# A change to a kernel

A Trainium2 kernel in Tile for eight cores. Each change is traced through the code before it is run; then its result is given, and at the end why.

## The inputs

From the reference program:

~~~python
D_MODEL = 2048
BATCH = 1
SEQ = 256
DEPTH = 2
N_META = 16
EPS = 1e-6
ATT_HEADS = 8
QK_NOPE = 128
QK_ROPE = 64
V_DIM = 128
Q_LORA = 512
KV_LORA = 256
ROPE_THETA = 10000.0
Q_BLOCK = 128
ATT_WIDTH = ATT_HEADS * V_DIM
SSM_GROUP = 16
SSM_WIDTH = D_MODEL - ATT_WIDTH
SSM_GROUPS = SSM_WIDTH // SSM_GROUP
SSM_STATE = 64
DT_MIN = 1e-3
DT_MAX = 1e-1
MIX_WIDTH = ATT_WIDTH + SSM_WIDTH
IN_COLS = Q_LORA + KV_LORA + QK_ROPE + SSM_WIDTH
D_FF = 5632
N_EXPERTS = 8
TOP_K = 2
D_FF_EXPERT = 1408
N_DENSE = (DEPTH + 1) // 2
N_MOE = DEPTH // 2
kernel_name = "hybrid_mla_s5_moe_encoder"
F32 = jnp.float32
~~~

The reference program's inputs, by name, type and shape, before any split over the cores:

~~~text
x: bfloat16 [1, 256, 2048]
meta_tokens: bfloat16 [16, 2048]
mix_norm: bfloat16 [2, 2048]
w_in: bfloat16 [2, 2048, 1856]
q_norm: bfloat16 [2, 512]
w_uq: bfloat16 [2, 512, 1536]
kv_norm: bfloat16 [2, 256]
w_ukv: bfloat16 [2, 256, 2048]
ssm_lambda_re: bfloat16 [2, 2, 64, 64]
ssm_lambda_im: bfloat16 [2, 2, 64, 64]
ssm_log_step: bfloat16 [2, 2, 64]
ssm_b_re: bfloat16 [2, 2, 64, 64, 16]
ssm_b_im: bfloat16 [2, 2, 64, 64, 16]
ssm_c_re: bfloat16 [2, 2, 64, 16, 64]
ssm_c_im: bfloat16 [2, 2, 64, 16, 64]
ssm_d: bfloat16 [2, 1024]
ssm_w_glu: bfloat16 [2, 1024, 1024]
attn_out_norm: bfloat16 [2, 1024]
ssm_out_norm: bfloat16 [2, 1024]
w_out: bfloat16 [2, 2048, 2048]
ffn_norm: bfloat16 [2, 2048]
dense_w_gate: bfloat16 [1, 2048, 5632]
dense_w_up: bfloat16 [1, 2048, 5632]
dense_w_down: bfloat16 [1, 5632, 2048]
moe_router: bfloat16 [1, 2048, 8]
moe_w_gate: bfloat16 [1, 8, 2048, 1408]
moe_w_up: bfloat16 [1, 8, 2048, 1408]
moe_w_down: bfloat16 [1, 8, 1408, 2048]
final_norm: bfloat16 [2048]
~~~

## The kernel

This version passes the check below. Parts that the changes do not touch are left out, as marked.

~~~python
import math
import numpy as np
from concourse import mybir
import concourse.bass as bass
F16 = mybir.dt.float16
BF = mybir.dt.bfloat16
F32 = mybir.dt.float32
U16 = mybir.dt.uint16
ALU = mybir.AluOpType
AF = mybir.ActivationFunctionType
AX = mybir.AxisListType
L = 272
META = 16
EPS = 1e-6
G8 = [list(range(8))]
R1, R2, R3, S, P = 0, 45056, 90112, 114688, 136960
MAGIC = 12582912.0
TWO_PI = 6.283185
def input_shard_spec():
    c8 = ("core_a", "core_b", "hbm")
    return {
        "w_uq": (None, None, c8),
# ... lines 23 to 43 left out
def _rope_consts():
    inv = 10000.0 ** (-np.arange(0, 64, 2, dtype=np.float64) / 64)
    ang = inv[:, None] * np.arange(L, dtype=np.float64)[None, :]
    c, s = np.cos(ang), np.sin(ang)
    cs = np.concatenate([c, c, s, s], 0)
    cd = np.concatenate([c, c, c, c], 0)
    sd = np.concatenate([s, s, s, s], 0)
    return cs, cd, sd
def kernel(tc, ins, outs):
    nc = tc.nc
    out = outs[0]
    V, A, PE, GP, SP = nc.vector, nc.scalar, nc.tensor, nc.gpsimd, nc.sync
    pid = SP.partition_id()
    cs, cd, sd = _rope_consts()
    top = np.arange(128) < 64
    half = lambda a, b: np.where(top, a, b)
    phs = np.stack([half(.25, 0), half(.5, .25), half(.25, .5), half(.5, -.25)], 1)
    nE = np.stack([8 - np.arange(8), np.arange(8) + 1], 1)
    nF = np.stack([np.arange(8), 7 - np.arange(8)], 1)
    NT = np.stack([nE, nE, nF, nF]).reshape(1, -1).repeat(128, 0)
    NM = np.stack([nE, nF]).reshape(1, -1).repeat(128, 0)
# ... lines 65 to 70 left out
    c4 = np.concatenate([(kk_[:, None] < kk_[None, :]).astype(np.float16), np.ones((128, 128), np.float16), np.tile(kk_[None, :].astype(np.float16), (128, 1))], 1)
# ... lines 72 to 74 left out
    d_c2 = nc.inline_tensor(c2, name="k_c2")
    rows = np.arange(832)
    mk = np.stack([np.where(rows < 512, 1 / 512, 0), np.where((rows >= 512) & (rows < 768), 1 / 256, 0)], 1).astype(np.float32)
    d_mk = nc.inline_tensor(mk, name="k_mk")
    eye8 = np.zeros((8, 128, 8), np.float32)
# ... lines 80 to 92 left out
    with tc.manual_schedule(engines={mybir.EngineType.SP, mybir.EngineType.PE, mybir.EngineType.DVE, mybir.EngineType.Activation, mybir.EngineType.Pool}), tc.sbuf_pool(name="main", bufs=1) as pool, tc.psum_pool(name="ps", bufs=8) as pp:
        cnt = [0]
        def T(off, shape, dt, name):
            cnt[0] += 1
            return pool.tile(list(shape), dt, offset=off, name=f"{name}_{cnt[0]}", tag=f"{name}_{cnt[0]}")
        def PS():
            cnt[0] += 1
            return pp.tile([128, 512], F32, name="ps", tag="ps")
        def mm(o, l, r, st, sp):
            PE.matmul(o, lhsT=l, rhs=r, start=st, stop=sp)
        def warm(n):
            if not n:
                return
            wps = PS()
            for _ in range(n):
                mm(wps[:, :], I16[:], I16[:].unsqueeze(1).to_broadcast([128, 4, 128]), True, True)
        def xchg(dst, src, repeat=None, rearrange=None):
            with tc.collective(replica_groups=G8, shared_outs=[dst], sems=1) as cc:
                (recv,) = cc.sems
                inc = cc.remote_dma_broadcast_einops(dst.bitcast(U16), src.bitcast(U16), remote_sem=recv, repeat=repeat, rearrange=rearrange)
                cc.wait_inc(recv, inc, acquire=[dst])
        class Multi:
            def __init__(self, dsts):
                self.cm = tc.collective(replica_groups=G8, shared_outs=dsts, sems=len(dsts))
                self.cc = self.cm.__enter__()
                self.sems = list(self.cc.sems)
            def send(self, dst, src, **kw):
                sem = self.sems.pop(0)
                inc = self.cc.remote_dma_broadcast_einops(dst.bitcast(U16), src.bitcast(U16), remote_sem=sem, **kw)
                self.cc.wait_inc(sem, inc, acquire=[dst])
                if not self.sems:
                    self.cm.__exit__(None, None, None)
        def xchgs(items):
            with tc.collective(replica_groups=G8, shared_outs=[d for d, *_ in items], sems=len(items)) as cc:
                incs = []
                for sem, (d, prep, kw) in zip(cc.sems, items):
                    srcap = prep()
                    incs.append(cc.remote_dma_broadcast_einops(d.bitcast(U16), srcap.bitcast(U16), remote_sem=sem, **kw))
                for sem, inc, (d, *_) in zip(cc.sems, incs, items):
                    cc.wait_inc(sem, inc, acquire=[d])
        gdump = nc.dram_tensor("gdump", [16, 4], F16, kind="Internal")
        gcnt = [0]
        def gate(t):
            g = gcnt[0]
            gcnt[0] += 1
            SP.dma_start(out=gdump[g:g + 1, 0:2], in_=t)
        pof = [P + 57184]
        def small(shape, dt, name):
            n = int(np.prod(shape[1:])) * (4 if dt == F32 else 2)
            t = T(pof[0], shape, dt, name)
            pof[0] += (n + 31) // 32 * 32
            assert pof[0] <= 196608 - 512
            return t
# ... lines 146 to 152 left out
        XS = R2 + 28672
# ... lines 154 to 165 left out
        PH = C2[:, 0:4]
        NT4 = C2[:, 4:68].rearrange("p (tj d) -> p tj d", d=2)
        NM2 = C2[:, 68:100].rearrange("p (tj d) -> p tj d", d=2)
        RJ = C2[:, 100:135]
        SGN = C2[:, 135:136]
        HPI = C2[:, 136:137]
        MHALF = C2[:, 137:145]
        ident = C1[:, 0:128]
        CS = C1[:, 128:400]
        C3 = T(P + 1600, [128, 544], F32, "c3")
        COSD, SIND = C3[:, 0:272], C3[:, 272:544]
# ... lines 177 to 180 left out
        IBF = T(P + 4544, [128, 128], BF, "ibf")
# ... lines 182 to 186 left out
        H = T(P + 4800, [128, 2, L], F32, "h")
        smw = {}
        def load_win(l, part):
            w = smw.setdefault(l, {})
            if part == 0:
                w["win"] = T(S, [128, 16, 232], BF, "win")
            wi = ins["w_in"][l].rearrange("(k p) f -> p k f", p=128)
            for h in range(2):
                ks = slice(8 * h, 8 * h + 8)
                if part == 0:
                    SP.dma_start(out=w["win"][:, ks, 0:104], in_=wi[:, ks, bass.ds(pid * 104, 104)])
                else:
                    SP.dma_start(out=w["win"][:, ks, 104:232], in_=wi[:, ks, bass.ds(pid * 128 + 832, 128)])
        def load_small(l):
            w = smw.setdefault(l, {})
            w["wq"] = T(S + 17664, [128, 5, 256], BF, "wq")
            w["wkv"] = T(S + 20224, [128, 4, 256], BF, "wkv")
# ... lines 204 to 212 left out
        def load_glu(l):
            w = smw[l]
            w["wglu"] = T(S + 15616, [128, 8, 128], BF, "wglu")
            SP.dma_start(out=w["wglu"][:], in_=ins["ssm_w_glu"][l].rearrange("(k p) f -> p k f", p=128))
            w["wout"] = T(S + 7424, [128, 16, 256], BF, "wout")
            for h in range(4):
                SP.dma_start(out=w["wout"][:, 4 * h:4 * h + 4, :], in_=ins["w_out"][l, 512 * h:512 * h + 512].rearrange("(k p) f -> p k f", p=128))
        rawb = T(P + 36832, [64, 2, 1024], BF, "rawb")
        rawc = T(R3 + 14848, [64, 16, 2, 64], BF, "rawc")
        def load_raw(i):
            nm = ("ssm_b_re", "ssm_b_im", "ssm_c_re", "ssm_c_im")[i]
            r = slice(32 * (i % 2), 32 * (i % 2) + 32)
            for dup in range(2):
                if i < 2:
                    SP.dma_start(out=rawb[r, dup, :], in_=ins[nm].rearrange("l d g a b -> (l d g) (a b)"))
                else:
                    SP.dma_start(out=rawc[r, :, dup, :], in_=ins[nm].rearrange("l d g a b -> (l d g) a b"))
        gsc = nc.dram_tensor("gsc", [2, 832], BF, kind="Internal")
# ... lines 231 to 242 left out
        def load_w0(k0, k1):
            for k in range(k0, k1):
                ksl = slice(128 * k, 128 * k + 128)
                SP.dma_start(out=W0[k // 8][:, k % 8, 0:704], in_=ins["dense_w_gate"][0, ksl, :])
                SP.dma_start(out=W0[k // 8][:, k % 8, 768:1408], in_=ins["dense_w_up"][0, ksl, 0:640])
        def load_w0_tail():
            for h in range(2):
                SP.dma_start(out=W0[h][:, :, 704:768], in_=ins["dense_w_up"][0, 1024 * h:1024 * h + 1024, 640:704].rearrange("(k p) f -> p k f", p=128))
# ... lines 251 to 256 left out
        def load_prm():
            for l in range(2):
                SP.dma_start(out=prm_b[0:104, l, 0:1], in_=gsc[l, bass.ds(pid * 104, 104)].unsqueeze(1))
        def load_prm2():
            for l in range(2):
                SP.dma_start(out=prm_b[:, l, 1:2], in_=ins["attn_out_norm"][l].unsqueeze(1))
                SP.dma_start(out=prm_b[:, l, 2:3], in_=ins["ssm_out_norm"][l].unsqueeze(1))
                SP.dma_start(out=prm_b[:, l, 3:5], in_=ins["ffn_norm"][l].rearrange("(k p) -> p k", p=128))
                SP.dma_start(out=prm_b[:, l, 5:7], in_=ins["mix_norm"][l, bass.ds(pid * 256, 256)].rearrange("(k p) -> p k", p=128))
                SP.dma_start(out=dtT[:, l, :], in_=ins["ssm_d"][l].rearrange("(g c) -> c g", c=16))
        onec = small([128, 4], BF, "onec")
        GP.memset(onec[:, 0:1], 1.0 / 2048)
        GP.memset(onec[:, 1:2], 1.0 / 1024)
        xo = [T(R2 + 23040 + 512 * j, [128, 256], BF, "xo") for j in range(3)]
        selb = T(P + 50176, [128, 256], F16, "selb")
        self_ = T(P + 45728, [128, 256], F32, "self")
# ... lines 273 to 280 left out
        def load_rest0():
            SP.dma_start(out=xo[0][0:16, :], in_=ins["meta_tokens"][:, bass.ds(pid * 256, 256)])
            SP.dma_start(out=xo[0][16:128, :], in_=ins["x"][0, 0:112, bass.ds(pid * 256, 256)])
            SP.dma_start(out=xo[1][:, :], in_=ins["x"][0, 112:240, bass.ds(pid * 256, 256)])
            SP.dma_start(out=xo[2][0:16, :], in_=ins["x"][0, 240:256, bass.ds(pid * 256, 256)])
            load_glu(0)
            SP.dma_start(out=wr[:], in_=ins["moe_router"][0, bass.ds(pid * 256, 256), :].rearrange("(k p) e -> p k e", p=128))
            SP.dma_start(out=e8[:], in_=d_e8[bass.ds(pid * 128, 128), :])
            load_prm2()
            load_w0(4, 16)
            load_w0_tail()
        lamT = small([128, 2, 32], F32, "lamT")
        RAW = T(R2 + 24576, [128, 4, 16, 32], F16, "RAW")
        dtv = small([128, 32], F32, "dtv")
        def ssm_lam():
            ps = PS()
            V.tensor_copy(lamt[:, :, 1, :], lamt[:, :, 0, :])
            for i in range(2):
                mm(ps[:, 32 * i:32 * i + 32], lamt[:, i].rearrange("r a b -> r (a b)"), IBF[0:32, 0:32], True, True)
            V.tensor_copy(lamT[:].rearrange("p a b -> p (a b)"), ps[:, 0:64])
            A.activation(out=dtv[:], in_=ldt[:], func=AF.Exp)
        def ssm_raw(i):
            for h in range(2):
                ps = PS()
                for c8 in range(8):
                    c = 8 * h + c8
                    if i == 0:
                        src = rawb[:].rearrange("r u (p c) -> r c (u p)", c=16)[:, c, :]
                    else:
                        src = rawc[:, c].rearrange("r u p -> r (u p)")
                    mm(ps[:, 64 * c8:64 * c8 + 64], src, IBF[0:64, 0:64], True, True)
                A.copy(RAW[:, 2 * i:2 * i + 2, 8 * h:8 * h + 8, :], ps[:].rearrange("p (c i r) -> p i c r", c=8, i=2))
        def build_ssm(l, B0, B):
            sl = slice(16 * l, 16 * l + 16)
            n = [0]
            def sm():
                n[0] += 64
                assert n[0] <= 1536
                return T(B0 + n[0] - 64, [128, 16], F32, "bs")
            def tt(o, a, b, op):
                V.tensor_tensor(out=o, in0=a, in1=b, op=op)
            def fl2(t):
                return t.rearrange("p a b -> p (a b)")
            ZA = B0 + 1536
# ... lines 325 to 329 left out
            def nfrac(o, a, t):
                V.tensor_scalar(out=t, in0=a, scalar1=MAGIC, scalar2=None, op0=ALU.add)
                V.scalar_tensor_tensor(out=o, in0=t, scalar=MAGIC, in1=a, op0=ALU.subtract, op1=ALU.subtract)
# ... lines 333 to 363 left out
            COS = T(P + 15776, [128, 16, 35], F32, "COS")
            SIN = T(P + 18016, [128, 16, 35], F32, "SIN")
# ... lines 366 to 379 left out
            SE = GP
            def st(o, a, b, op):
                SE.tensor_tensor(out=o, in0=a, in1=b, op=op)
# ... lines 383 to 396 left out
            def pterm(o, ta, xa):
                tt(o, tT[:, ta].unsqueeze(2).to_broadcast(sh), xa.unsqueeze(1).to_broadcast(sh), ALU.mult)
            EG = T(ZA, [128, 8, 16, 16], F16, "EG")
            tmpb = T(ZA + 4096, [128, 8, 16, 16], F16, "tmpb")
            ET = T(P + 22496, [128, 16, 128], F16, "ET") if l else T(R3 + 14848, [128, 16, 192], F16, "ET")
            Fm = T(P + 26592, [128, 8, 16, 16], F16, "Fm")
            F2 = T(P + 30688, [128, 128, 16], F16, "F2")
            M = T(P + 34784, [128, 8, 128], F16, "M")
# ... lines 405 to 410 left out
            x2 = T(B0 + 13312, [128, 16, 16], F32, "x2")
            bc = lambda a: a.unsqueeze(1).to_broadcast([128, 16, 16])
            st(x1[:], Cre, bc(sre[:]), ALU.mult)
            st(x2[:], Cim, bc(sim[:]), ALU.mult)
# ... lines 415 to 445 left out
            KC = T(ZA, [128, 8, 240], F16, "KC")
# ... lines 447 to 483 left out
        def rs_tok(ms_src, n, name, eps=False):
            r = T(misc(n * 4), [128, n], F32, name)
            if eps:
                V.tensor_scalar(out=r[:], in0=ms_src, scalar1=EPS, scalar2=None, op0=ALU.add)
                ms_src = r[:]
            GP.tensor_tensor(out=r[:], in0=ms_src, in1=MHALF[:, 0:n], op=ALU.pow)
            return r
        mof = [0]
        def misc(nbytes):
            nb = (nbytes + 31) // 32 * 32
            if mof[0] + nb > 1024:
                mof[0] = 0
            o = P + 50688 + mof[0]
            mof[0] += nb
            return o
        def rows_of(dst, cols, tts, doff, scale=None):
            ps = PS()
            w = tts[-1][1] - tts[0][0]
            for j, (a, b) in enumerate(tts):
                a0 = a - tts[0][0]
                mm(ps[:, a0:a0 + b - a], cols[0:b - a, j:j + 1].to_broadcast([b - a, 128]), ident[0:b - a, 0:b - a], True, True)
            A.copy(dst, ps[:, 0:w])
            return ps
        def part_ss(sqs, col, tts, base):
            ps = PS()
            for j, (a, b) in enumerate(tts):
                for i, s in enumerate(sqs):
                    mm(ps[:, j:j + 1], s[:, a - base:a - base + 128], col, i == 0, i == len(sqs) - 1)
            return ps
        T0 = [(0, 128), (128, 256), (256, 272)]
        T1 = [(16, 144), (144, 272)]
        warm(8)
        ssm_lam()
        warm(5)
        B = {}
        bgen = build_ssm(0, R3, B)
        next(bgen)
        XT = T(P + 6976, [128, 16, L], BF, "xt0")
        win0 = smw[0]["win"]
        wg32 = T(R2 + 12288, [128, 16, 104], F32, "wg32")
        whi = T(R2 + 5312, [128, 16, 104], F16, "whi")
        wlo = T(R2 + 8640, [128, 16, 104], F16, "wlo")
        wu0 = T(R2 + 40960, [128, 16, 128], F16, "wu0")
        def xtr(k0, k1):
            for k in range(k0, k1):
                ps = PS()
                for j, (a, b) in enumerate(T0):
                    mm(ps[:, a:b], xt[j][0:b - a, 128 * k:128 * k + 128], IBF[0:b - a, 0:b - a], True, True)
                if k % 2 == 0:
                    V.tensor_copy(XT[:, k, :], ps[:, 0:L])
                else:
                    A.copy(XT[:, k, :], ps[:, 0:L])
        ss0 = small([128, 3], F32, "ss0")
        GP.memset(ss0[:], 0.0)
        junk = T(R2 + 18944, [128, 2048], BF, "junk")
        sq8 = T(R3 + 23552, [128, 1], F32, "sq8")
        sel8 = T(R3 + 23616, [128, 16], F32, "sel8")
        def ssq(j):
            a, b = T0[j]
            if j == 2:
                A.activation(out=junk[:, 0:256], in_=xq[:], func=AF.Square, scale=2048.0 ** -0.5, accum_out=sq8[:])
                return
            A.activation(out=junk[0:b - a, :], in_=xt[j][0:b - a, :], func=AF.Square, scale=2048.0 ** -0.5, accum_out=ss0[0:b - a, j:j + 1])
        def wfold(h):
            ks = slice(8 * h, 8 * h + 8)
            gbc = lambda n: gm0[:, ks].unsqueeze(2).to_broadcast([128, 8, n])
            GP.tensor_tensor(out=wg32[:, ks], in0=win0[:, ks, 0:104], in1=gbc(104), op=ALU.mult)
            GP.tensor_copy(whi[:, ks], wg32[:, ks])
        def ufold(h):
            ks = slice(8 * h, 8 * h + 8)
            gbc = lambda n: gm0[:, ks].unsqueeze(2).to_broadcast([128, 8, n])
            GP.tensor_tensor(out=wu0[:, ks], in0=win0[:, ks, 104:232], in1=gbc(128), op=ALU.mult)
        def wfold2(h):
            ks = slice(8 * h, 8 * h + 8)
            V.tensor_tensor(out=wlo[:, ks], in0=wg32[:, ks], in1=whi[:, ks], op=ALU.subtract)
# ... lines 559 to 572 left out
        V.tensor_copy(ss0[0:16, 2:3], ps[0:16, 0:1])
        warm(4)
        rh0t = rs_tok(ss0[:], 3, "rh0", True)
        wfold2(0)
        wfold2(1)
        ufold(0)
        ufold(1)
        def prep0():
            V.tensor_copy(mkb[0:104, :], mkf[0:104, :])
            V.tensor_copy(prm[:, :, 0:1], prm_b[:, :, 0:1])
        def own_h():
            for m in range(2):
                ps = PS()
                for j, (a, b) in enumerate(T0):
                    mm(ps[:, a:b], xo[j][0:b - a, 128 * m:128 * m + 128], IBF[0:b - a, 0:b - a], True, True)
                A.copy(H[:, m, :], ps[:, 0:L])
        def send_A(l, gcol, hsq, pre, mx, XGs, fill):
            mA = [T(P + 56064 + 544 * g, [128, L + 6 * g], F16, "mA") for g in range(2)]
            GP.memset(hsq[:, :, L:384], 0.0)
            for g in range(2):
                pre(g)
                V.tensor_scalar(out=mA[g][:, 0:L], in0=H[:, g, :], scalar1=prm[:, l, gcol + g:gcol + g + 1], scalar2=None, op0=ALU.mult)
                A.activation(out=hsq[:, g, 0:L], in_=H[:, g, :], func=AF.Square)
                if g == 0:
                    mx.send(XGs[0][:], mA[0][:], repeat="R p f -> S p R f")
            ps = part_ss([hsq[:, 0], hsq[:, 1]], onec[:, 0:1], T0, 0)
            V.tensor_scalar(out=mA[1][:, L:].bitcast(F32), in0=ps[:, 0:3], scalar1=EPS / 8, scalar2=None, op0=ALU.add)
            mx.send(XGs[1][:], mA[1][:], repeat="R p f -> S p R f")
            warm(fill)
        def recv_A(XGs):
            ms = T(misc(12), [128, 3], F32, "msA")
            V.tensor_reduce(out=ms[:], in_=XGs[1][:, :, L:].bitcast(F32).rearrange("p r c -> p c r"), axis=AX.X, op=ALU.add)
            return rs_tok(ms[:], 3, "rA")
        def a_tiles():
            return [T(P + 6976 + 4352 * g, [128, 8, L + 6 * g], F16, "XG") for g in range(2)]
        KE = [2 * i for i in range(8)] + [2 * i + 1 for i in range(8)]
        def mixer(l, get_x, rh, B, TA, W, loads, hooks):
            hk = lambda nm: hooks.get(nm, lambda: None)()
            q0 = 0 if l == 0 else META
            nq = L - q0
            tq = T0 if l == 0 else T1
            n3 = len(tq)
            XO = P + 6976
            nh = 1 if l else 2
            CW = nh * L
            psc, psu = PS(), PS()
            cws = [lambda k: W["win"][:, k, 0:104]] if l else [lambda k: whi[:, k, :], lambda k: wlo[:, k, :]]
            uw = (lambda k: W["win"][:, k, 104:232]) if l else (lambda k: wu0[:, k, :])
            Rh = T(TA + 22272, [128, L], F32, "Rh")
            KO = KE if l else list(range(16))
# ... lines 623 to 627 left out
            rows_of(Rh[:], rh(), T0, TA + 19104)
            hk("rows")
            for cw in cws[1:]:
                for k in range(16):
# ... lines 632 to 660 left out
            CG = T(P + 36832, [128, 8, L + 12], F16, "CG") if l else T(R2 + 28672, [128, 8, CW + 12], F16, "CG")
            xchg(CG[:], mC[:], repeat="R p f -> S p R f")
            loads(0, CG[0:1, 0, 0:2])
            for k in [] if l else KO[8:]:
                mm(psu[:, 0:L], uw(k), get_x(k), False, k == 15)
            hk("postC")
            def ssm():
                u16 = T(TA, [128, L], F16, "u16")
# ... lines 669 to 674 left out
                    dst = ut[:, :, 4 * hf:4 * hf + 4, :].rearrange("k g t c -> k t g c")
                    srcp = ps[0:34, :].rearrange("k (t g c) -> k t g c", t=4, g=8)
                    if hf == 0:
                        V.tensor_copy(dst, srcp)
                    else:
                        A.copy(dst, srcp)
                U = T(TA + 2592, [128, 8, 34], F16, "U")
                ps = PS()
                for g in range(8):
                    mm(ps[:, 34 * g:34 * g + 34], ut[:, g].rearrange("k t c -> k (t c)"), I16[0:34, 0:34], True, True)
                V.tensor_copy(U[:].rearrange("p g k -> p (g k)"), ps[:, 0:L])
                yield
                v = T(TA + 5312, [128, 16, 35], F32, "v")
                Gs = T(TA + 7552, [128, 16, 35], F32, "Gs")
                Hc = T(TA + 9792, [128, 16, 35], F16, "Hc")
                Hs = T(TA + 10912, [128, 16, 35], F16, "Hs")
                fl = lambda t: t.rearrange("p a b -> p (a b)")
                GP.memset(v[:, :, 0:1], 0.0)
                for d in range(2):
                    p1, p2 = PS(), PS()
                    for g in range(8):
                        rhs = U[:, g, :] if d == 0 else U[:, g, ::-1]
                        cl = slice(34 * g, 34 * g + 34)
                        mm(p1[:, cl], B["ET"][:, 8 * d + g, 0:128], rhs, True, True)
                        if l == 0:
                            mm(p2[:, cl], B["ET"][:, 8 * d + g, 64:192], rhs, True, True)
                            continue
                        mm(p2[0:64, cl], B["ET"][:, 8 * d + g, 64:128], rhs, True, True)
                        mm(p2[64:128, cl], B["ET"][:, 8 * d + g, 0:64], rhs, True, True)
                    yield
                    tA = T(TA + 3136, [128, 8, 34], F32, "tA")
                    tB = T(TA + 4224, [128, 8, 34], F32, "tB")
                    ds = slice(8 * d, 8 * d + 8)
                    V.tensor_tensor(out=tA[:], in0=p1[:, 0:L].rearrange("p (g k) -> p g k", g=8), in1=B["COS"][:, ds, 1:35], op=ALU.mult)
                    V.tensor_tensor(out=tB[:], in0=p2[:, 0:L].rearrange("p (g k) -> p g k", g=8), in1=B["SIN"][:, ds, 1:35], op=ALU.mult)
                    V.tensor_tensor(out=v[:, ds, 1:35], in0=tA[:], in1=tB[:], op=ALU.add)
                    V.tensor_tensor_scan(out=fl(Gs[:, ds]), data0=fl(B["D0"][:, ds]), data1=fl(v[:, ds]), initial=0.0, op0=ALU.mult, op1=ALU.add)
                    for o, tb in ((Hc, "COS"), (Hs, "SIN")):
                        ov_ = o[:, ds, 0:34] if d == 0 else o[:, ds, 33::-1]
                        V.tensor_tensor(out=ov_, in0=Gs[:, ds, 0:34], in1=B[tb][:, ds, 0:34], op=ALU.mult)
                yield
                ysb = T(TA + 544, [34, 8, 8, 16], F16, "ysb")
                for hf in range(2):
                    ps = PS()
                    for j in range(4):
                        g = 4 * hf + j
                        o = ps[0:34, 128 * j:128 * j + 128]
                        for d in range(2):
                            mm(o, Hc[:, 8 * d + g, 0:34], B["F"][:, :, 8 * d + g], d == 0, False)
                            mm(o, Hs[:, 8 * d + g, 0:34], B["F2"][:, :, 8 * d + g], False, False)
                        mm(o, U[:, g, :], B["M"][:, g, :], False, True)
                    dst = ysb[:, :, 4 * hf:4 * hf + 4, :].rearrange("k t g c -> k g t c")
                    srcp = ps[0:34, :].rearrange("k (g t c) -> k g t c", t=8, g=4)
                    if hf == 0:
                        V.tensor_copy(dst, srcp)
                    else:
                        A.copy(dst, srcp)
                psy = PS()
                for t in range(8):
                    mm(psy[:, t:L:8], ysb[:, t].rearrange("k g c -> k (g c)"), I16[0:34, 0:34], True, True)
                y = psy[:, q0:L]
                w1 = T(TA + 3136, [128, nq], F32, "w1")
                w2 = T(TA + 4224, [128, nq], F32, "w2")
                g2 = T(TA + 12032, [128, nq], F32, "g2")
                A.activation(out=w1[:], in_=y, func=AF.Square)
                V.scalar_tensor_tensor(out=w1[:], in0=w1[:], scalar=1.0 / 0.044715, in1=y, op0=ALU.add, op1=ALU.mult)
                A.activation(out=w2[:], in_=w1[:], func=AF.Tanh, scale=0.044715 * math.sqrt(2.0 / math.pi))
                mG = T(P + 52288, [128, nq], F16, "mG")
                V.scalar_tensor_tensor(out=mG[:], in0=w2[:], scalar=1.0, in1=y, op0=ALU.add, op1=ALU.mult)
                V.scalar_tensor_tensor(out=g2[:], in0=w2[:], scalar=1.0, in1=y, op0=ALU.add, op1=ALU.mult)
                GG = T(P + 41376, [128, 8, nq], F16, "GG")
                OG = T(S if l else P + 36832, [128, 8, nq + 2 * n3], F16, "OG")
                SG = T(P + 45728, [128, 8, nq + 2 * n3], F16, "SG")
                mx_ = Multi([GG[:], OG[:], SG[:]])
                mxs.append((mx_, OG, SG))
                mx_.send(GG[:], mG[:], repeat="R p f -> S p R f")
                loads(1, GG[0:1, 0, 0:2])
                yield (g2, GG)
            def att():
                V.tensor_scalar(out=W["wq"][:, :, 192:224], in0=W["wq"][:, :, 160:192], scalar1=-1.0, scalar2=None, op0=ALU.mult)
                V.tensor_copy(W["wq"][:, :, 224:256], W["wq"][:, :, 128:160])
                if l == 0:
                    V.tensor_copy(selb[:], self_[:])
                msc = T(misc(24), [128, 3 + n3], F32, "msc")
                V.tensor_reduce(out=msc[:], in_=CG[:, :, CW:CW + 6 + 2 * n3].bitcast(F32).rearrange("p r c -> p c r"), axis=AX.X, op=ALU.add)
                rc = rs_tok(msc[:], 3 + n3, "rc")
                rkv = rc[:, 0:3]
                yield
                Rk = T(TA + 15840, [128, L], F32, "Rk")
                rows_of(Rk[:], rkv, T0, TA + 19104)
                yield
                qn = T(XO, [128, nq], F32, "qn")
                qr = T(XO + 1088, [128, nq], F32, "qr")
                kn = T(XO + 2176, [128, L], F32, "kn")
                kr = T(XO + 3264, [128, L], F32, "kr")
                psk, pa, pb = PS(), PS(), PS()
                for h in range(nh):
                    hs = slice(h * L, h * L + L)
                    for s in range(4):
                        mm(psk[:, 0:L], W["wkv"][:, s, 0:128], CG[:, 4 + s, hs], s + h == 0, s == 3 and h == nh - 1)
                    mm(pa[:, 0:L], selb[:, 0:128], CG[:, 7, hs], h == 0, h == nh - 1)
                    mm(pb[:, 0:L], selb[:, 128:256], CG[:, 7, hs], h == 0, h == nh - 1)
                kt = T(TA + 20640, [128, L], F32, "kt")
                V.tensor_tensor(out=kt[:], in0=pa[:, 0:L], in1=COSD, op=ALU.mult)
                V.tensor_tensor(out=kr[:], in0=pb[:, 0:L], in1=SIND, op=ALU.mult)
                V.tensor_tensor(out=kr[:], in0=kr[:], in1=kt[:], op=ALU.add)
                V.tensor_tensor(out=kn[:], in0=psk[:, 0:L], in1=Rk[:], op=ALU.mult)
                yield
                psq, psr = PS(), PS()
                for o, c0 in ((psr, 128), (psq, 0)):
                    for h in range(nh):
                        for s in range(5):
                            mm(o[:, 0:nq], W["wq"][:, s, c0:c0 + 128], CG[:, s, h * L + q0:h * L + L], s + h == 0, s == 4 and h == nh - 1)
                V.tensor_tensor(out=qr[:], in0=psr[:, 0:nq], in1=CS[:, q0:L], op=ALU.mult)
                A.copy(qn[:], psq[:, 0:nq])
                sc = 192.0 ** -0.5
                srq = T(misc(12), [128, n3], F32, "srq")
                V.tensor_scalar(out=srq[:], in0=rc[:, 3:3 + n3], scalar1=sc, scalar2=None, op0=ALU.mult)
                yield
                Vv = T(XO + 4352, [128, 3, 128], F16, "Vv")
                psv = PS()
                for j, (a, b) in enumerate(T0):
                    for s in range(4):
                        mm(psv[0:b - a, 128 * j:128 * j + 128], CG[:, 4 + s, a:b], W["wkv"][:, s, 128:256], s == 0, s == 3)
                for j, (a, b) in enumerate(T0):
                    A.activation(out=Vv[0:b - a, j, :], in_=psv[0:b - a, 128 * j:128 * j + 128], func=AF.Copy, scale=rkv[0:b - a, j:j + 1])
                yield
                Pm = T(XO + 5120, [128, 3, L], F16, "Pm")
                PT = T(XO + 6752, [128, 3, nq], F16, "PT")
                mx = T(misc(12), [128, 3], F32, "mx")
                nb = T(misc(12), [128, 3], F32, "nb")
                sm_ = T(misc(12), [128, 3], F32, "sm")
                dg = T(TA + 19104, [128, 3, 128], F16, "dg")
                psS = []
                for j, (a, b) in enumerate(tq):
                    n = b - a
                    pss = PS()
                    mm(pss[0:n, 0:L], qn[:, a - q0:b - q0], kn[:], True, False)
                    mm(pss[0:n, 0:L], qr[:, a - q0:b - q0], kr[:], False, True)
                    psS.append(pss)
                    V.reduce_max(out=mx[0:n, j:j + 1], in_=pss[0:n, 0:L], axis=AX.X)
                    V.tensor_scalar(out=nb[0:n, j:j + 1], in0=mx[0:n, j:j + 1], scalar1=srq[0:n, j:j + 1], scalar2=-1.0, op0=ALU.mult, op1=ALU.mult)
                    A.activation(out=Pm[0:n, j, :], in_=pss[0:n, 0:L], func=AF.Exp, scale=srq[0:n, j:j + 1], bias=nb[0:n, j:j + 1], accum_out=sm_[0:n, j:j + 1])
                warm(3)
                yield
                pst = [PS() for _ in range(3)]
                for j, (a, b) in enumerate(tq):
                    n = b - a
                    V.reciprocal(out=sm_[0:n, j:j + 1], in_=sm_[0:n, j:j + 1])
                    V.tensor_scalar(out=dg[0:n, j, :], in0=ident[0:n, :], scalar1=sm_[0:n, j:j + 1], scalar2=None, op0=ALU.mult)
                    for i, (ka, kb) in enumerate(T0):
                        mm(pst[i][0:kb - ka, a - q0:b - q0], Pm[0:n, j, ka:kb], dg[0:n, j, 0:n], True, True)
                for i, (ka, kb) in enumerate(T0):
                    if i == 1:
                        V.tensor_copy(PT[0:kb - ka, i, :], pst[i][0:kb - ka, 0:nq])
                    else:
                        A.copy(PT[0:kb - ka, i, :], pst[i][0:kb - ka, 0:nq])
                warm(1)
                pso = PS()
                for i, (ka, kb) in enumerate(T0):
                    mm(pso[:, 0:nq], Vv[0:kb - ka, i, :], PT[0:kb - ka, i, :], i == 0, i == 2)
                yield
                mO = T(P + 53408, [128, nq + 2 * n3], F16, "mO")
                sq2 = T(TA + 21728, [128, 384], BF, "sq2")
                if n3 == 3:
                    GP.memset(sq2[:, nq:], 0.0)
                A.activation(out=sq2[:, 0:nq], in_=pso[:, 0:nq], func=AF.Square)
                V.tensor_scalar(out=mO[:, 0:nq], in0=pso[:, 0:nq], scalar1=prm[:, l, 1:2], scalar2=None, op0=ALU.mult)
                ps = part_ss([sq2[:]], onec[:, 1:2], tq, q0)
                mv = mO[:, nq:].bitcast(F32)
                V.tensor_scalar(out=mv, in0=ps[:, 0:n3], scalar1=EPS / 8, scalar2=None, op0=ALU.add)
                mx_, OG, SG = mxs[0]
                mx_.send(OG[:], mO[:], repeat="R p f -> S p R f")
                yield OG
            mxs = []
            gs, ga = ssm(), att()
            next(gs)
            hk("postU")
            next(ga)
            if l == 0:
                hk("att0")
                next(ga)
                hk("att0b")
                next(ga)
                next(gs)
                next(gs)
                next(gs)
            else:
                next(gs)
                next(gs)
                next(gs)
                next(ga)
                next(ga)
            hk("rot")
            next(ga)
            hk("att1b")
            next(ga)
            hk("att1")
            g2, GG = next(gs)
            next(ga)
            next(ga)
            psg = PS()
            kg = 4 if l else 8
            for k in range(kg):
                mm(psg[:, 0:nq], W["wglu"][:, k, :], GG[:, k, :], k == 0, k == 7)
            OG = next(ga)
            for k in range(kg, 8):
                mm(psg[:, 0:nq], W["wglu"][:, k, :], GG[:, k, :], k == 0, k == 7)
            def glu():
                warm(3)
                th = T(TA + 22272, [128, nq], F32, "th")
                A.activation(out=th[:], in_=psg[:, 0:nq], func=AF.Tanh, scale=0.25)
                V.scalar_tensor_tensor(out=g2[:], in0=th[:], scalar=1.0, in1=g2[:], op0=ALU.add, op1=ALU.mult)
                mS = T(P + 52832, [128, nq + 2 * n3], F16, "mS")
                sq3 = T(TA + 14208, [128, 384], BF, "sq3")
                if n3 == 3:
                    GP.memset(sq3[:, nq:], 0.0)
                A.activation(out=sq3[:, 0:nq], in_=g2[:], func=AF.Square, scale=0.25)
                V.tensor_scalar(out=mS[:, 0:nq], in0=g2[:], scalar1=prm[:, l, 2:3], scalar2=0.25, op0=ALU.mult, op1=ALU.mult)
                ps = part_ss([sq3[:]], onec[:, 1:2], tq, q0)
                mv = mS[:, nq:].bitcast(F32)
                V.tensor_scalar(out=mv, in0=ps[:, 0:n3], scalar1=EPS / 8, scalar2=None, op0=ALU.add)
                mx_, OG, SG = mxs[0]
                mx_.send(SG[:], mS[:], repeat="R p f -> S p R f")
                warm(2)
                return SG
            SG = glu()
            def omm(pw, buf, kb0, m):
                for k in range(8):
                    mm(pw[m][:, 0:nq], W["wout"][:, kb0 + k, 128 * m:128 * m + 128], buf[:, k, 0:nq], k == 0, k == 7)
            def oadd(pw, R, m, E):
                t = T(TA + (3136 if E is V else 5312) + 1088 * m, [128, nq], F32, "wo")
                V.tensor_tensor(out=t[:], in0=pw[m][:, 0:nq], in1=R[:], op=ALU.mult)
                E.tensor_tensor(out=H[:, m, q0:L], in0=H[:, m, q0:L], in1=t[:], op=ALU.add)
            po, pz = [PS(), PS()], [PS(), PS()]
            def orow_r(buf):
                ms = T(misc(12), [128, n3], F32, "ms")
                V.tensor_reduce(out=ms[:], in_=buf[:, :, nq:].bitcast(F32).rearrange("p r c -> p c r"), axis=AX.X, op=ALU.add)
                return rs_tok(ms[:], n3, "rs")
            def orow_R(r, ro):
                R = T(ro, [128, nq], F32, "R")
                rows_of(R[:], r[:], tq, TA + 19104)
                return R
            rO = orow_r(OG)
            omm(po, OG, 0, 0)
            omm(po, OG, 0, 1)
            RO = orow_R(rO, TA + 16928)
            rS = orow_r(SG)
            omm(pz, SG, 8, 0)
            RS = orow_R(rS, TA + 18016)
            oadd(po, RO, 0, GP)
            oadd(po, RO, 1, GP)
            omm(pz, SG, 8, 1)
            return lambda m: oadd(pz, RS, m, V)
        def glu_hid(pg, pu, R, R05, n, hid_out, i, base, rows=128):
            a = T(base, [128, n], F32, "ga")
            b = T(base + 1088, [128, n], F32, "gb")
            t = T(base + 2176 + 1088 * (i % 2), [128, n], F32, "gt")
            V.tensor_tensor(out=a[0:rows], in0=pg, in1=R[0:rows], op=ALU.mult)
            V.tensor_tensor(out=b[0:rows], in0=pu, in1=R05[0:rows], op=ALU.mult)
            A.activation(out=t[0:rows], in_=a[0:rows], func=AF.Tanh, scale=0.5)
            V.scalar_tensor_tensor(out=t[0:rows], in0=t[0:rows], scalar=1.0, in1=a[0:rows], op0=ALU.add, op1=ALU.mult)
            V.tensor_tensor(out=hid_out, in0=t[0:rows], in1=b[0:rows], op=ALU.mult)
        def loads0(step, t):
            if step == 0:
                gate(t)
                load_rest0()
        def rows0():
            prep0()
            next(bgen)
            next(bgen)
        def postC0():
            ssm_raw(0)
        def postU0():
            ssm_raw(1)
            next(bgen)
            next(bgen)
        def nx():
            next(bgen)
        def nxx():
            next(bgen)
            next(bgen)
        def nx2():
            next(bgen)
            next(bgen)
            warm(4)
            next(bgen)
        def att1():
            for _ in bgen:
                pass
            A.activation(out=sq8[:], in_=sq8[:], func=AF.Exp)
            V.tensor_copy(prm[:, :, 1:8], prm_b[:, :, 1:8])
            own_h()
        fin = mixer(0, lambda k: XT[:, k, :], lambda: rh0t[:], B, R2, smw[0], loads0, {"rows": rows0, "postC": postC0, "postU": postU0, "att0": nx2, "att0b": nx, "rot": nxx, "att1b": nx, "att1": att1})
        hsq = T(R2 + 5312, [128, 2, 384], BF, "hsq")
        XG = a_tiles()
        send_A(0, 3, hsq, fin, Multi([t[:] for t in XG]), XG, 5)
        rA = recv_A(XG)
        gate(XG[1][0:1, 0, 0:2])
        DD = T(R3, [128, 6, 2048], BF, "DD")
        for k in range(6):
            n = 128 if k < 5 else 64
            if n == 64:
                GP.memset(DD[64:128, k, :], 0.0)
            SP.dma_start(out=DD[0:n, k, :], in_=ins["dense_w_down"][0, 128 * k:128 * k + n, :])
        load_win(1, 0)
        load_win(1, 1)
        load_small(1)
        load_glu(1)
        MG = [T(R2 + 22528 * i, [128, 8, 1408], BF, "MG") for i in range(2)]
        MU = [T(R1 + 22528 * i, [128, 8, 1408], BF, "MU") for i in range(2)]
        def load_moe(t, nm, k0, k1):
            for k in range(k0, k1):
                SP.dma_start(out=t[k // 8][:, k % 8, :], in_=ins[nm][0, 0, 128 * k:128 * k + 128, :])
        B1 = {}
        bgen = build_ssm(1, R2 + 28672, B1)
        RF = T(P + 49024, [128, L], F32, "RF")
        load_moe(MG, "moe_w_gate", 0, 8)
        hid = T(P + 45728, [128, 6, L], F16, "hid0")
        GP.memset(hid[64:128, 5, :], 0.0)
        wsel = lambda k: (W0[k // 8], k % 8)
        xk = lambda k: XG[k % 2][:, k // 2, 0:L]
        for f in range(5):
            pg, pu = PS(), PS()
            for o, w, ks in ((pg, 0, KE[:8]), (pu, 768, KE[:8]), (pg, 0, KE[8:]), (pu, 768, KE[8:])) if f == 0 else ((pg, 0, KE), (pu, 768, KE)):
                for k in ks:
                    t, kk = wsel(k)
                    mm(o[:, 0:L], t[:, kk, w + 128 * f:w + 128 * f + 128], xk(k), k == 0, k == 15)
                if f == 0 and w == 0 and ks[-1] == 15:
                    rows_of(RF[:], rA[:], T0, P + 36832)
                    for _ in range(3):
                        next(bgen)
                elif f and w == 0:
                    next(bgen)
                    if f in (1, 4):
                        next(bgen)
            glu_hid(pg[:, 0:L], pu[:, 0:L], RF, RF, L, hid[:, f, :], f, P + 51712)
        pg = PS()
        for k in range(16):
            t, kk = wsel(k)
            mm(pg[:, 0:L], t[:, kk, 640:768], xk(k), k == 0, k == 15)
        glu_hid(pg[0:64, 0:L], pg[64:128, 0:L], RF, RF, L, hid[0:64, 5, :], 5, P + 51712, rows=64)
        XG1 = a_tiles()
        src = [T(o, [128, 8, L], F16, "a2s") for o in (R1, R1 + 4352)]
        dst = [T(P + 36832 + 4352 * g, [128, 8, L], F16, "a2d") for g in range(2)]
        for m in [2 * i for i in range(8)] + [2 * i + 1 for i in range(8)]:
            if m == 0:
                pd = [PS(), PS()]
                for m_ in (0, 2):
                    for k in range(5):
                        mm(pd[m_ // 2][:, 0:L], DD[:, k, 128 * m_:128 * m_ + 128], hid[:, k, :], k == 0, False)
            ps = pd[m // 2] if m in (0, 2) else PS()
            for k in range(5 if m in (0, 2) else 0, 6):
                mm(ps[:, 0:L], DD[:, k, 128 * m:128 * m + 128], hid[:, k, :], k == 0, k == 5)
            if (m // 2) % 2 == 0:
                V.tensor_scalar(out=src[m % 2][:, m // 2, :], in0=ps[:, 0:L], scalar1=0.5, scalar2=None, op0=ALU.mult)
            else:
                A.activation(out=src[m % 2][:, m // 2, :], in_=ps[:, 0:L], func=AF.Copy, scale=0.5)
            if m == 0:
                load_moe(MU, "moe_w_up", 8, 16)
                next(bgen)
            if m == 4:
                for _ in bgen:
                    pass
            if m == 14:
                mx1 = Multi([dst[0][:], dst[1][:], XG1[0][:], XG1[1][:]])
            if m >= 14:
                mx1.send(dst[m % 2][:], src[m % 2][:], rearrange="R p S f -> S p R f")
        def sum_dst(m):
            ps = PS()
            for r in range(8):
                mm(ps[:, 0:L], I16[:], dst[m][:, r, :], r == 0, r == 7)
            warm(4 - 2 * m)
            V.tensor_tensor(out=H[:, m, :], in0=H[:, m, :], in1=ps[:, 0:L], op=ALU.add)
        NQ = 256
        hsq = T(R3 + 5312, [128, 2, 384], BF, "hsq")
        send_A(1, 5, hsq, sum_dst, mx1, XG1, 0)
        rA1 = recv_A(XG1)
        gate(XG1[1][0:1, 0, 0:2])
        load_moe(MG, "moe_w_gate", 8, 11)
        def loads1(step, t):
            gate(t)
            if step == 0:
                load_moe(MG, "moe_w_gate", 11, 16)
                load_moe(MU, "moe_w_up", 0, 8)
        fin = mixer(1, lambda k: XG1[k % 2][:, k // 2, 0:L], lambda: rA1[:], B1, R3, smw[1], loads1, {})
        warm(3)
        fin(0)
        fin(1)
        MD1 = T(R3, [128, 6, 2048], BF, "MD1")
        MD2 = T(S, [128, 5, 2048], BF, "MD2")
        C4 = T(P + 1600, [128, 384], F16, "c4")
        SP.dma_start(out=C4[:], in_=d_c4[:, :])
        TRI, ON16, IOTA = C4[:, 0:128], C4[:, 128:256], C4[:, 256:384]
        V.tensor_tensor(out=wrg[:], in0=wr[:], in1=prm[:, 1, 3:5].unsqueeze(2).to_broadcast([128, 2, 8]), op=ALU.mult)
        hg = T(P + 56064, [128, 2, NQ], F16, "hg")
        for g in range(2):
            V.tensor_scalar(out=hg[:, g, :], in0=H[:, g, META:L], scalar1=prm[:, 1, 3 + g:4 + g], scalar2=None, op0=ALU.mult)
        hsq = T(R3 + 23360, [128, 2, NQ], BF, "hsq")
        for g in range(2):
            A.activation(out=hsq[:, g, :], in_=H[:, g, META:L], func=AF.Square)
        pst, psl = [PS(), PS()], PS()
        for j in range(2):
            for g in range(2):
                mm(psl[:, 9 * j:9 * j + 8], H[:, g, META + 128 * j:META + 128 * j + 128], wrg[:, g, :], g == 0, g == 1)
        for j in range(2):
            for g in range(2):
                mm(pst[j][:, 128 * g:128 * g + 128], hg[:, g, 128 * j:128 * j + 128], I16[:], True, True)
            for g in range(2):
                mm(psl[:, 9 * j + 8:9 * j + 9], hsq[:, g, 128 * j:128 * j + 128], onec[:, 0:1], g == 0, g == 1)
        mL = T(P + 52736, [128, 36], F16, "mL")
        V.tensor_copy(mL[:].bitcast(F32), psl[:, 0:18])
        XL = T(P + 52832, [128, 8, 36], F16, "XL")
        mT = T(P + 51712, [128, 512], F16, "mT")
        XT2 = T(P + 6976, [128, 8, 512], F16, "XT2")
        rsrc = T(P + 22496, [128, 8, 2, 32], F16, "rsrc")
        rdst = T(P + 23520, [128, 8, 2, 32], F16, "rdst")
        def prep_x():
            A.copy(mT[:, 0:256], pst[0][:, 0:256])
            V.tensor_copy(mT[:, 256:512], pst[1][:, 0:256])
            return mT[:]
        def prep_r():
            V.tensor_copy(rsrc[:].rearrange("p s g t -> p g s t"), H[:, :, META:L].rearrange("p g (s t) -> p g s t", s=8))
            return rsrc[:]
        xchgs([(XL[:], lambda: mL[:], dict(repeat="R p f -> S p R f")),
               (XT2[:], prep_x, dict(repeat="R p f -> S p R f")),
               (rdst[:], prep_r, dict(rearrange="R p S g t -> S p R g t"))])
        warm(6)
        gate(rdst[0:1, 0, 0, 0:2])
        for k in range(11):
            t, kk = (MD1, k) if k < 6 else (MD2, k - 6)
            SP.dma_start(out=t[:, kk, :], in_=ins["moe_w_down"][0, 0, 128 * k:128 * k + 128, :])
        gft = T(P + 53760, [128, 512], BF, "gft")
        for q in range(4):
            SP.dma_start(out=gft[32 * q:32 * q + 32, :], in_=ins["final_norm"][512 * q:512 * q + 512].unsqueeze(0).to_broadcast([32, 512]))
        qs1 = T(P + 54784, [128, 32], F32, "qs1")
        QS = T(P + 54912, [128, 128], F32, "QS")
        GP.tensor_tensor(out=qs1[:], in0=ident[:, 0:32], in1=ident[:, 32:64], op=ALU.add)
        GP.tensor_tensor(out=qs1[:], in0=qs1[:], in1=ident[:, 64:96], op=ALU.add)
        GP.tensor_tensor(out=qs1[:], in0=qs1[:], in1=ident[:, 96:128], op=ALU.add)
        GP.tensor_copy(QS[:].rearrange("p (q t) -> p q t", q=4), qs1[:].unsqueeze(1).to_broadcast([128, 4, 32]))
        qo = [P + 27392]
        def Q(shape, dt, name):
            n = int(np.prod(shape[1:])) * (2 if dt in (F16, BF) else 4)
            t = T(qo[0], shape, dt, name)
            qo[0] += (n + 31) // 32 * 32
            assert qo[0] <= P + 28640
            return t
        lgm = Q([128, 2, 9], F32, "lgm")
        V.tensor_reduce(out=lgm[:].rearrange("p j c -> p (j c)"), in_=XL[:].bitcast(F32).rearrange("p r c -> p c r"), axis=AX.X, op=ALU.add)
        m8 = Q([128, 2, 8], F32, "m8")
        for j in range(2):
            V.max(out=m8[:, j, :], in_=lgm[:, j, 0:8])
        lo8 = Q([128, 2, 8], F32, "lo8")
        V.tensor_tensor(out=lo8[:], in0=lgm[:, :, 0:8], in1=e8[:].unsqueeze(1).to_broadcast([128, 2, 8]), op=ALU.mult)
        lo = Q([128, 2], F32, "lo")
        V.tensor_reduce(out=lo[:], in_=lo8[:], axis=AX.X, op=ALU.add)
        mask = Q([128, 2], F32, "mask")
        V.tensor_tensor(out=mask[:], in0=lo[:], in1=m8[:, :, 1], op=ALU.is_ge)
        rr = rs_tok(lgm[:, :, 8], 2, "rr", True)
        mask16 = Q([128, 2], F16, "mask16")
        V.tensor_copy(mask16[:], mask[:])
        psp = PS()
        mm(psp[:, 0:1], TRI, mask16[:, 0:1], True, True)
        mm(psp[:, 1:2], TRI, mask16[:, 1:2], True, False)
        mm(psp[:, 1:2], ON16, mask16[:, 0:1], False, True)
        mm(psp[:, 2:3], ON16, mask16[:, 0:1], True, False)
        mm(psp[:, 2:3], ON16, mask16[:, 1:2], False, True)
        warm(4)
        mr = Q([128, 2], F32, "mr")
        V.tensor_tensor(out=mr[:], in0=mask[:], in1=rr[:], op=ALU.mult)
        pos = Q([128, 4], F32, "pos")
        V.tensor_copy(pos[:, 0:3], psp[:, 0:3])
        ST = T(P + 19872, [128, 2, 128], F16, "ST")
        SG_ = T(P + 20896, [128, 2, 128], F16, "SGt")
        S2 = T(P + 20384, [128, 2, 128], F16, "S2")
        XA = T(P + 45728, [128, 16, 128], F16, "XA")
        hid = T(P + 24576, [128, 11, 128], F16, "hid1")
        Y = T(P + 15776, [128, 2048], F16, "Y")
        src = [T(P + 28640 + 4096 * h, [128, 8, 8, 32], F16, "a2s") for h in range(2)]
        dst = [T(P + 36832 + 4096 * h, [128, 8, 8, 32], F16, "a2d") for h in range(2)]
        for j in range(2):
            V.tensor_scalar(out=ST[:, j, :], in0=IOTA, scalar1=pos[:, j:j + 1], scalar2=mr[:, j:j + 1], op0=ALU.is_equal, op1=ALU.mult)
        cnt_i = Q([128, 1], mybir.dt.int32, "cnt")
        V.tensor_copy(cnt_i[:], pos[:, 2:3])
        ga = Q([128, 2, 2], F32, "ga")
        V.tensor_tensor(out=ga[:, :, 0], in0=m8[:, :, 1], in1=m8[:, :, 0], op=ALU.subtract)
        V.tensor_tensor(out=ga[:, :, 1], in0=lo[:], in1=m8[:, :, 0], op=ALU.subtract)
        V.tensor_tensor(out=ga[:], in0=ga[:], in1=rr[:].unsqueeze(2).to_broadcast([128, 2, 2]), op=ALU.mult)
        A.activation(out=ga[:], in_=ga[:], func=AF.Exp)
        go = Q([128, 2], F32, "go")
        V.tensor_scalar(out=go[:], in0=ga[:, :, 0], scalar1=2.0, scalar2=2.0, op0=ALU.mult, op1=ALU.add)
        V.reciprocal(out=go[:], in_=go[:])
        V.tensor_tensor(out=go[:], in0=go[:], in1=ga[:, :, 1], op=ALU.mult)
        V.tensor_tensor(out=go[:], in0=go[:], in1=mask[:], op=ALU.mult)
        def moe_gather():
            for q in range(4):
                ps = PS()
                for i in range(4):
                    k = 4 * q + i
                    for j in range(2):
                        mm(ps[:, 128 * i:128 * i + 128], XT2[:, k // 2, 256 * j + 128 * (k % 2):256 * j + 128 * (k % 2) + 128], ST[:, j, :], j == 0, j == 1)
                o = XA[:, 4 * q:4 * q + 4, :].rearrange("p a b -> p (a b)")
                if q % 2 == 0:
                    V.tensor_copy(o, ps[:])
                else:
                    A.copy(o, ps[:])
        def moe_s2():
            for j in range(2):
                V.tensor_scalar(out=SG_[:, j, :], in0=IOTA, scalar1=pos[:, j:j + 1], scalar2=go[:, j:j + 1], op0=ALU.is_equal, op1=ALU.mult)
            ps = PS()
            for j in range(2):
                mm(ps[:, 128 * j:128 * j + 128], SG_[:, j, :], I16[:], True, True)
            A.copy(S2[:].rearrange("p j t -> p (j t)"), ps[:, 0:256])
# ... lines 1189 to 1220 left out
            def scatter(q):
                for m in range(4 * q, 4 * q + 4):
                    ps = PS()
                    mm(ps[:, 0:256], Y[:, 128 * m:128 * m + 128], S2[:].rearrange("p j t -> p (j t)"), True, True)
                    o = src[(m % 4) // 2][:, :, 4 * (m % 2) + m // 4, :]
                    i_ = ps[:, 0:256].rearrange("p (s t) -> p s t", s=8)
                    if not first:
                        V.tensor_tensor(out=o, in0=o, in1=i_, op=ALU.add)
                    elif m % 2 == 0:
                        V.tensor_copy(o, i_)
                    else:
                        A.copy(o, i_)
# ... lines 1233 to 1247 left out
        with tc.If(nrt > 128):
# ... lines 1249 to 1253 left out
            moe_ffn(False)
        xchgs([(dst[h][:], lambda h=h: src[h][:], dict(rearrange="R p S m t -> S p R m t")) for h in range(2)])
        pso = [PS(), PS()]
        sqf = T(P + 17984, [128, 512], BF, "sqf")
# ... lines 1258 to 1273 left out
        FG = [T(P + 6976 + 4096 * h, [128, 8, 256], BF, "FG") for h in range(2)]
        mF = [T(P + 19072 + 512 * h, [128, 256], BF, "mF") for h in range(2)]
        def prep_f(h):
            V.scalar_tensor_tensor(out=mF[h][:], in0=pso[h][:, 0:256], scalar=rf[:, 0:1], in1=gft[:, 256 * h:256 * h + 256], op0=ALU.mult, op1=ALU.mult)
            return mF[h][:]
        xchgs([(FG[h][:], lambda h=h: prep_f(h), dict(repeat="R p f -> S p R f")) for h in range(2)])
        for h in range(2):
            for q in range(4):
                (SP if q % 2 == 0 else A).dma_start(out=ov[q][:, :, 256 * h:256 * h + 256], in_=FG[h][32 * q:32 * q + 32])
~~~

## The check

Each version is built for the chip and then run in the instruction-level simulator with its race detector on. The run must end, and the outputs must be finite and agree with the reference within bounds. A version can fail by a data race, a semaphore race, a deadlock, NaN or inf, wrong values, a read of memory that it has not written, or a refusal by the build. The simulator fills memory that was never written with NaN and refuses most reads of bytes that still belong to an earlier tile. Tile gives a tile its slot at its first write; tiles of one tag take their slots in the order in which the code first writes them, while other ready work may be reordered; a deadlock over slots is found when the kernel is built.

## Change 1, to the kernel above

~~~diff
--- before.py
+++ after.py
@@ -896,7 +896,10 @@
                 V.tensor_scalar(out=mv, in0=ps[:, 0:n3], scalar1=EPS / 8, scalar2=None, op0=ALU.add)
                 mx_, OG, SG = mxs[0]
                 mx_.send(SG[:], mS[:], repeat="R p f -> S p R f")
-                warm(2)
+                if l:
+                    warm(2)
+                else:
+                    own_h()
                 return SG
             SG = glu()
             def omm(pw, buf, kb0, m):
@@ -964,7 +967,6 @@
                 pass
             A.activation(out=sq8[:], in_=sq8[:], func=AF.Exp)
             V.tensor_copy(prm[:, :, 1:8], prm_b[:, :, 1:8])
-            own_h()
         fin = mixer(0, lambda k: XT[:, k, :], lambda: rh0t[:], B, R2, smw[0], loads0, {"rows": rows0, "postC": postC0, "postU": postU0, "att0": nx2, "att0b": nx, "rot": nxx, "att1b": nx, "att1": att1})
         hsq = T(R2 + 5312, [128, 2, 384], BF, "hsq")
         XG = a_tiles()
~~~

### Trace

1. Hunk one, in `glu()`: after `mx_.send(SG[:], mS[:], ...)`, layer 1 keeps `warm(2)`, while layer 0 drops it and calls `own_h()`. That call takes two PSUM tiles of tag `ps`, reads `xo[0..2]` and `IBF`, and writes `H`. Hunk two, in `att1()`: the `own_h()` call is removed. The hook's other work stays (the rest of `bgen`, the `Exp` on `sq8`, the `prm` copy). No semaphore is added or removed.

2. Names. `own_h` is defined in `kernel` before `mixer` is called, so the closure resolves inside `glu`. `l` is the mixer's argument: l=0 takes the else branch, l=1 takes `warm(2)`. Layer 1 calls `own_h` in neither version, so `H` is initialised exactly once.

3. First readers of `H`. In `mixer(0)`, `H` is next touched by `E.tensor_tensor(out=H[:, m, q0:L], in0=H[:, m, q0:L], ...)` in `oadd`, called after `SG = glu()`. The write by `A.copy(H[:, m, :], ps[:, 0:L])` still comes earlier in the code, on tracked tiles. In the printed lines nothing between `att1` and `glu` reads `H`: `next(gs)`, the last `att` steps and the `wglu` matmuls use other buffers.

4. PSUM. Each trip m=0 and m=1 takes one `ps` tile and fills columns 0:128, 128:256 and 256:272, which is 1088 bytes of a 2 KiB bank. Live around it is `psg`, read by the `Tanh` before. `po` and `pz` (four tiles) are taken only afterwards. `warm(2)` took one tile and now two are taken. Each is evacuated by an ACT copy that needs no later tile, so eight slots suffice.

5. Source bytes. `xo = [T(R2 + 23040 + 512 * j, [128, 256], BF, "xo") ...]`: xo[0] holds R2+23040..23552, xo[1] ..24064, xo[2] ..24576. For layer 0 the call passes `TA` = R2. Which mixer tiles meet these ranges?

6. Candidates: `dg` is 19104..19872, `kt` 20640..21728, and `sq2` 21728+768=22496; all end below 23040. `sq3` is 14208..14976. `Rh` is 22272+272*4=23360, so it covers 320 bytes of xo[0]; it is made before `loads(0, ...)` reloads the range, so it belongs to the earlier side. `th = T(TA + 22272, [128, nq], F32, "th")` has nq=272 at l=0, so it is also 22272..23360. It overlaps xo[0] in 23040..23360, bf16 columns 0 to 159.

7. Order before the change: `own_h` ran in `att1`, ahead of `glu()`, so xo[0]'s last accessors came before the first write of `th`. After the change, `A.activation(out=th[:], in_=psg[:, 0:nq], func=AF.Tanh, scale=0.25)` stands before `own_h`. xo[0] then still has readers to come: for m=0, `xo[0][0:128, 0:128]`, and for m=1, columns 128:256.

8. Can `th` take its place? Its bytes belong to xo[0] until that tile is released, and the release depends on all of its accessors, the two `own_h` matmuls with j=0 included. So the Tanh must wait for those PE matmuls.

9. Can PE reach them first? PE is among the manually scheduled engines, so its order is the code's. Ahead of `own_h` stands `part_ss([sq3[:]], onec[:, 1:2], tq, q0)`. It reads `sq3`, written by the `Square` of `g2`, which comes from `in0=th[:]`, which comes from the Tanh. The chain closes: Tanh waits for xo[0]'s release, the release for `own_h` on PE, `own_h` stands behind `part_ss`, and `part_ss` waits for the Tanh. ACT is ordered likewise: the copies into `H` follow the Tanh and the Square.

10. If the overlap were instead not held back, xo[0] columns 0 to 159 would hold fp32 Tanh bits when transposed, spoiling tokens 0 to 127 of `H`. The overlap is harmful either way; only the form differs.

11. Remaining place: xo[1] and xo[2] meet neither `th` nor another printed layer-0 mixer tile, and `RAW` starts at R2+24576, exactly at the end of xo[2]. `IBF` at P+4544 ends at P+4800, where `H` begins. Parts of `ssm` are left out and do not bear on this.

12. Weighing: the one fault is the crossed lifetime of `th` and xo[0]. It is fixed by code order, so it occurs on every schedule. With release after the last accessor, the expected form is a slot cycle found at build; a refused read of overwritten bytes is second, and wrong values third.

Verdict before the run: it deadlocks (chance of passing: 4 in 100).

### Result

The version deadlocked.

~~~text
concourse.bass_interp.DeadlockException: Deadlock detected!
Tile th_211_1041 (needed by I-1042, InstActivation from kernel.py::886) is waiting for a slot of tag 'th_211' (without tag= or offset=, a tile's tag is its name) of pool 'main' (bufs=1); live tiles on the bytes of that tag's free slots: xo_31_169.
If tiles on the same bytes must be live at the same time, give one of them other bytes, for example with offset= or a larger ring window.
Core 0, ins I-1043, InstTensorScalarPtr from kernel.py::887 deadlocked waiting for instruction I-1042, InstActivation from kernel.py::886 to complete in instruction I-1043
Core 0, ins I-1047, InstActivation from kernel.py::892 deadlocked waiting for instruction I-1043, InstTensorScalarPtr from kernel.py::887 to complete in instruction I-1047
Core 0, ins I-1047, InstActivation from kernel.py::892 deadlocked waiting for instruction I-1042, InstActivation from kernel.py::886 to start in instruction I-1047
Core 0, ins I-1048, InstTensorScalarPtr from kernel.py::893 deadlocked waiting for instruction I-1043, InstTensorScalarPtr from kernel.py::887 to complete in instruction I-1048
Core 0, ins I-1050, InstMatmult from kernel.py::102 deadlocked waiting for instruction I-1047, InstActivation from kernel.py::892 to complete in instruction I-1050
Core 0, ins I-1051, InstMatmult from kernel.py::102 deadlocked waiting for instruction I-1047, InstActivation from kernel.py::892 to complete in instruction I-1051
Core 0, ins I-1051, InstMatmult from kernel.py::102 deadlocked waiting for instruction I-1050, InstMatmult from kernel.py::102 to start in instruction I-1051
Core 0, ins I-1052, InstMatmult from kernel.py::102 deadlocked waiting for instruction I-1051, InstMatmult from kernel.py::102 to start in instruction I-1052
Core 0, ins I-1052, InstMatmult from kernel.py::102 deadl
~~~

## Trying a fix

Steps 6 to 9 found this fault. `th_211_1041` is the tile of the Tanh, I-1042 at line 886, and `xo_31_169` is xo[0]; I-1050 and I-1051 are PE matmuls behind the `Square` I-1047, likely those of `part_ss`. `th` needs bytes whose users are finished: those of `kt`.

~~~diff
--- before.py
+++ after.py
@@ -883,5 +883,5 @@
             def glu():
                 warm(3)
-                th = T(TA + 22272, [128, nq], F32, "th")
+                th = T(TA + 20640, [128, nq], F32, "th")
                 A.activation(out=th[:], in_=psg[:, 0:nq], func=AF.Tanh, scale=0.25)
                 V.scalar_tensor_tensor(out=g2[:], in0=th[:], scalar=1.0, in1=g2[:], op0=ALU.add, op1=ALU.mult)
~~~

`th` now covers TA+20640 to at most TA+21728, the bytes of `kt`, whose last reader is the add into `kr`, well before the Tanh. It ends where `sq2` begins and lies above `dg`, which ends at 19872. xo[0] keeps its bytes until `own_h`, which no longer blocks the Tanh. The remaining risks are a left-out tile on the `kt` bytes or on the longer-lived `xo` bytes; both look small. Chance of passing: 93 in 100.

The patched version passed the check.

The run confirms that `th` on the bytes of `kt` ends the deadlock and that no other fault stopped the check; the patched version was not run on a chip. The patch cures the fault and keeps the whole change: `own_h()` still follows the send of layer 0. It moves `th` in layer 1 as well, where it was not at fault. That no left-out tile on those bytes blocks `th` was assumed from the printed lines, and the run bears it out.

## Why change 1 failed

The deciding rule comes from the message: a tile placed by offset waits for its slot while an earlier tile is live on any of its bytes, and a tile stays live until its last use. When that last use stands, on an engine kept in code order, behind work that needs the waiting tile, neither can go first. Before the change, `att1()` called `own_h()` ahead of `glu()`, so `xo[0]` had no reader left when `th` was first written.

On a chip. The build stops while the instructions are being ordered, so no program exists and nothing reaches a chip.

The trace in hindsight. The forecast of the trace was right. Steps 6, 8 and 9 decided it, and they hold: the overlap, the wait for release and the order on PE. The result settles the alternative of step 10: the overlap is held back, and no data is spoiled. Step 12 ranked the slot cycle first, and that is what came. Steps 3 and 11 rested partly on left-out lines; the pass of the patched version, which keeps the moved call, showed no fault hidden there.

To carry over. When a block that last reads an offset-placed tile is moved later, compare that tile's byte range with every tile first written between the old and the new place. If one overlaps, check whether the moved readers depend on that first write, either through their data or because they stand, on an in-order engine, behind work that depends on it.
